# A change to a kernel

A Trainium2 kernel in raw Bass. Each change is traced through the code before it is run; then its result is given, and at the end why.

## The inputs

From the reference program:

~~~python
D_MODEL = 1024
BATCH = 1
SEQ = 512
DEPTH = 2
N_A_LAYERS = DEPTH // 2
N_B_LAYERS = DEPTH - N_A_LAYERS
CONV_WIDTH = 31
D_FF = 2816
FFN_CONV_WIDTH = 3
N_HEADS = 8
HEAD_DIM = 64
V_DIM = 2 * HEAD_DIM
Q_BLOCK = 128
EPS = 1e-6
NEG_INF = -1e30
kernel_name = "yoco_conformer_diffattn_convffn"
_drawn_inputs = setup_inputs
def setup_inputs(seed: int = 0) -> dict:
    key = jax.random.key(seed)
    ks = iter(jax.random.split(key, 40))
    def nrm(shape, scale):
        return jax.random.normal(next(ks), shape, jnp.float32) * scale
    def gain(shape):
        return 1.0 + 0.05 * jax.random.normal(next(ks), shape, jnp.float32)
    na, nbl, d = N_A_LAYERS, N_B_LAYERS, D_MODEL
    qk_width = N_HEADS * 2 * HEAD_DIM
    v_width = N_HEADS * V_DIM
    return {
        "x": nrm((BATCH, SEQ, d), 1.0),
        "conv_norm_g": gain((na, d)),
        "conv_pw1_w": nrm((na, d, 2 * d), d ** -0.5),
        "conv_pw1_b": nrm((na, 2 * d), 0.02),
        "conv_dw_w": nrm((na, CONV_WIDTH, d), CONV_WIDTH ** -0.5),
        "conv_dw_b": nrm((na, d), 0.02),
        "conv_ln_g": gain((na, d)),
        "conv_ln_b": nrm((na, d), 0.02),
        "conv_pw2_w": nrm((na, d, d), d ** -0.5),
        "conv_pw2_b": nrm((na, d), 0.02),
        "kv_norm_g": gain((d,)),
        "w_k": nrm((d, qk_width), d ** -0.5),
        "w_v": nrm((d, v_width), d ** -0.5),
        "k_norm_g": gain((HEAD_DIM,)),
        "attn_norm_g": gain((nbl, d)),
        "w_q": nrm((nbl, d, qk_width), d ** -0.5),
        "q_norm_g": gain((nbl, HEAD_DIM)),
        "lambda_q1": nrm((nbl, HEAD_DIM), 0.1),
        "lambda_k1": nrm((nbl, HEAD_DIM), 0.1),
        "lambda_q2": nrm((nbl, HEAD_DIM), 0.1),
        "lambda_k2": nrm((nbl, HEAD_DIM), 0.1),
        "subln_g": gain((nbl, V_DIM)),
        "w_o": nrm((nbl, v_width, d), v_width ** -0.5),
        "ffn_norm_g": gain((DEPTH, d)),
        "ffn_w_in": nrm((DEPTH, d, 2 * D_FF), d ** -0.5),
        "ffn_dw_w": nrm((DEPTH, FFN_CONV_WIDTH, 2 * D_FF), FFN_CONV_WIDTH ** -0.5),
        "ffn_dw_b": nrm((DEPTH, 2 * D_FF), 0.02),
        "ffn_w_out": nrm((DEPTH, D_FF, d), D_FF ** -0.5),
    }
def setup_inputs(seed=0):
    import zlib
    import numpy as np
    out = dict(_drawn_inputs(seed))
    spreads = {}
    factors = {'conv_ln_b': 2.674,
     'k_norm_g': 3.409,
     'attn_norm_g': 3.393,
     'q_norm_g': 2.799,
     'lambda_k1': 4.885,
     'lambda_q2': 5.458,
     'lambda_k2': 8.0,
     'ffn_dw_b': 2.812}
    for name, (base, spread) in spreads.items():
        noise = np.random.default_rng([zlib.crc32(name.encode()), seed]).standard_normal(out[name].shape)
        drawn = base * np.exp(spread * noise) if base else spread * noise
        out[name] = __import__('jax').numpy.asarray(drawn.astype(out[name].dtype))
    for name, factor in factors.items():
        out[name] = (out[name] * factor).astype(out[name].dtype)
    return out
~~~

## The kernel

This version passes the check below. Parts that the changes do not touch are left out, as marked.

~~~python
import math
from contextlib import ExitStack, contextmanager
import numpy as np
import concourse.bass as bass
from concourse import mybir
F32 = mybir.dt.float32
F32R = mybir.dt.float32r
BF16 = mybir.dt.bfloat16
ALU = mybir.AluOpType
ACT = mybir.ActivationFunctionType
AX_X = mybir.AxisListType.X
P = 128
D = 1024
SEQ = 512
KT = D // P
TB = SEQ // P
TAPS = 31
D_FF = 2816
FT = D_FF // P
FTAPS = 3
HEADS = 8
HD = 64
VD = 2 * HD
EPS = 1e-6
NEG = -1e30
LAM_INIT = 0.8 - 0.6 * math.exp(-0.3)
RING = 2
SLOT = KT * 2 * P
TILE0 = 2
GROUPS = HEADS // 2
CHUNKS = [KT, KT, FT - 2 * KT]
DVE_TILES = [0, 1, 2, 3]
PE_TILES = [4, 5, 6, 7]
PHASES = 2
FIRST_PARAMS = 3 * KT
WARM = 14
OFFSETS = (TAPS + 1) // PHASES
BAND = (TAPS + 2) * HD
HALF_SEQ = SEQ // PHASES
PHASE_COLS = HALF_SEQ + OFFSETS - 1
BANDS = PHASES * len(PE_TILES)
PARAM_WIDTHS = [
    ("conv_norm_g", KT), ("pw1_b", 2 * KT), ("dw_w", KT * TAPS), ("dw_b", KT), ("ln_g", KT), ("ln_b", KT),
    ("pw2_b", KT), ("kv_norm_g", KT), ("attn_norm_g", KT), ("ffn_norm_g", 2 * KT), ("ffn_dw_w", 2 * 2 * FT * FTAPS),
    ("ffn_dw_b", 2 * 2 * FT), ("k_norm_g", 1), ("q_norm_g", 1), ("subln_g", 1),
]
PARAM_AT = {}
N_PARAMS = 0
for _name, _width in PARAM_WIDTHS:
    PARAM_AT[_name] = N_PARAMS
    N_PARAMS += _width
def unit_plan():
    first, widths = {}, []
    def phase(name, count, width=SLOT):
        first[name] = len(widths)
        widths.extend([width] * count)
    def ffn(layer):
        for c, tiles in enumerate(CHUNKS):
            phase(("in", layer, c), tiles)
            phase(("out", layer, c), KT // 2, tiles * 2 * P)
# ... lines 61 to 68 left out
FIRST, WIDTHS, STARTS = unit_plan()
UNITS = len(WIDTHS)
SETS = [[3], [2, 0], [1]]
ORDER = [b for blocks in SETS for b in blocks]
PLACE = {b: ORDER.index(b) for b in ORDER}
SET_OF = {b: n for n, blocks in enumerate(SETS) for b in blocks}
COLUMN = {3: 0, 2: 0, 0: 3 * P, 1: 0}
TRI = {b: b * (b + 1) // 2 * P for b in ORDER}
def component(h, n, c):
    return 8 * h + 2 * PLACE[SETS[n][0]] + (c + 1) * len(SETS[n])
SLOTS = [["turn K"], [], ["turn C"], ["turn Q"], ["output"], ["score A"], ["norm output"], ["score B"],
         [], ["turn A", "turn output"], ["score C"], ["turn B"]]
LATE = ("turn C", "output", "norm output", "turn output")
LEAD = 20
WO_PAIRS = [2, 3, 0, 1]
PART = 5
HELD = 6
FILL = {q: [("part",) + divmod(n, PART) for n in (2 * q, 2 * q + 1)] for q in range(10)}
# ... lines 87 to 90 left out
PART_ADDED = {3: 0, 5: 1, 8: 2, 10: 3}
LETTER = {"A": 0, "B": 1, "C": 2}
# ... lines 93 to 105 left out
class Own:
    def __init__(self, engine, semaphore):
        self.engine, self.semaphore, self.base, self.count = engine, semaphore, 0, 0
    def mark(self, instruction):
        instruction.then_inc(self.semaphore, 1)
        self.count += 1
        return self.count
    def wait(self, count):
        self.engine.wait_ge(self.semaphore, self.base + count)
    @contextmanager
    def loop(self, times, each):
        before = self.base + self.count
        with self.engine.Fori(0, times) as i:
            self.base, self.count = before + each * i, 0
            yield i
            assert self.count == each, (self.count, each)
        self.base, self.count = before + each * times, 0
def trunk(nc, x_t, stream, params, lambdas, out_t):
    with ExitStack() as ctx:
        def sb(name, shape, dtype=F32):
            return ctx.enter_context(nc.sbuf_tensor(name, shape, dtype))
        def sem(name):
            return ctx.enter_context(nc.semaphore(name))
        HOME = 2048
        top = -(-nc.sbuf_base // HOME) * HOME
        def put(name, at, shape, dtype=F32):
            size = 2 if dtype == BF16 else 4
            end = at + -(-math.prod(shape[1:]) * size // 64) * 64
            return nc.alloc_sbuf_tensor_at(name, shape, dtype, offset=at)[(slice(None),) * len(shape)], end
        x, at = put("x", top, [P, KT, SEQ])
        xg_hi, at = put("xg_hi", at, [P, KT, SEQ], F32R)
        xg_lo, at = put("xg_lo", at, [P, KT, SEQ], F32R)
        w_raw, at = put("w_raw", at, [P, RING, SLOT])
        w_hi, at = put("w_hi", at, [P, RING, SLOT], F32R)
        w_lo, at = put("w_lo", at, [P, RING, SLOT], F32R)
        wo_hi = xg_hi.rearrange("p (j k) s -> p j (k s)", j=2)
        wo_lo = xg_lo.rearrange("p (j k) s -> p j (k s)", j=2)
        par, at = put("par", at, [P, N_PARAMS])
        ident, at = put("ident", at, [P, P])
        ones, at = put("ones", at, [P, P])
        ident16, at = put("ident16", at, [P, P], BF16)
        mask16, at = put("mask16", at, [P, P], BF16)
        small, at = put("small", at, [P, 128])
        conv_area = -(-at // HOME) * HOME
        at = conv_area
        act_hi, at = put("act_hi", at, [P, KT, SEQ], F32R)
# ... lines 152 to 172 left out
        sq, at = put("sq", area, [P, 2, SEQ])
        sq_sum, at = put("sq_sum", at, [P, SEQ])
        rs, at = put("rs", at, [P, SEQ])
        ms, own_area = put("ms", at, [P, SEQ])
        UP = SEQ + FTAPS - 1
        ffn_u, at = put("ffn_u", own_area, [P, 4, UP])
        ffn_t, at = put("ffn_t", at, [P, 4, SEQ])
        CP = SEQ + TAPS - 1
        conv_u, at = put("conv_u", conv_area, [P, KT, CP])
        u2, at = put("u2", at, [P, BANDS, PHASE_COLS])
        assert at <= area
        conv_a, at = put("conv_a", own_area, [P, 2, SEQ])
        conv_b, at = put("conv_b", at, [P, SEQ])
        conv_c, at = put("conv_c", at, [P, KT, SEQ])
        ln_sq, at = put("ln_sq", at, [P, 2, SEQ])
        band_sb, at = put("band_sb", at, [P, 2 * SLOT])
        zeros = band_sb[:, 2 * SLOT - BAND:2 * SLOT]
        neg_mean = conv_a[:, 0, :]
        lam_in, at = put("lam_in", at, [P, 4, HD])
        lam_prod, at = put("lam_prod", at, [P, 2, HD])
        v_hi, at = put("v_hi", area, [P, 2, TB, 2 * VD], F32R)
        v_lo, at = put("v_lo", at, [P, 2, TB, 2 * VD], F32R)
        k_sb, at = put("k_sb", at, [P, 2, TB, 2 * P])
        q_sb, at = put("q_sb", at, [P, 2, TB, 2 * P])
        kq_sq, at = put("kq_sq", at, [P, TB, 2 * P])
        kT_hi, at = put("kT_hi", at, [P, SEQ], F32R)
        kT_lo, at = put("kT_lo", at, [P, SEQ], F32R)
        qT_hi, at = put("qT_hi", at, [P, SEQ], F32R)
        qT_lo, at = put("qT_lo", at, [P, SEQ], F32R)
        dT_hi, at = put("dT_hi", at, [P, 10 * P], F32R)
        dT_lo, at = put("dT_lo", at, [P, 10 * P], F32R)
        prob, at = put("prob", at, [P, 2, 2, SEQ])
        o_sb, at = put("o_sb", at, [P, TB, VD])
        bank = [ctx.enter_context(nc.psum_tensor(f"bank{n}", [P, SEQ], F32)) for n in range(8)]
        CONV = (4, 5, 6)
        BIAS = 3
        VAR = 0
        band = nc.dram_tensor("band", (len(PE_TILES), P, BAND), F32, kind="Internal").ap()
        NORM = 7
        WO_LAST = (4, 5, 6, 2)
# ... lines 213 to 216 left out
        w_in = [sem(f"w_in{n}") for n in range(RING)]
# ... lines 218 to 222 left out
        w_lo_done = sem("w_lo_done")
        tiles = sem("tiles")
# ... lines 225 to 247 left out
        c_sig = sem("c_sig")
        c_u = sem("c_u")
        pad_done = sem("pad_done")
        c_tap = sem("c_tap")
        c_done = sem("c_done")
        zeros_set = sem("zeros_set")
        band_zero = [sem(f"band_zero{n}") for n in range(2)]
        band_set = sem("band_set")
        band_in = [sem(f"band_in{n}") for n in range(4)]
        band_used = sem("band_used")
        band_out = sem("band_out")
        u_split = sem("u_split")
        bias_summed = sem("bias_summed")
        bias_mm = sem("bias_mm")
        mean_mm = sem("mean_mm")
# ... lines 263 to 296 left out
        def p(name, n=0, width=1):
            at = PARAM_AT[name] + n
            return par[:, bass.ds(at, width)]
        gains = {"conv": ("conv_norm_g", 0), "ffn0": ("ffn_norm_g", 0), "kqv": None, "ffn1": ("ffn_norm_g", KT)}
        row_gain = {FIRST["kqv"] + 3 * g + u: ("kv_norm_g", "attn_norm_g", "kv_norm_g")[u]
                    for g in range(GROUPS) for u in range(3)}
        XG = {"conv": 0, "ffn0": KT, "kqv": 2 * KT, "ffn1": 3 * KT}
        SQ = XG
        def band_slot(n):
            return n if n < 2 else 2 + n % 2
        def band_home(n):
            return w_raw[:, n, 0:SLOT] if n < 2 else band_sb[:, (n % 2) * SLOT:(n % 2 + 1) * SLOT]
        def band_count(n):
            return 32 if n < 2 else 32 * (n // 2)
        block = ctx.enter_context(nc.Block())
        @block.sync
        def _(sp):
            sp.dma_start(par[:, 0:FIRST_PARAMS], params[:, 0:FIRST_PARAMS]).then_inc(par_in, 16)
            sp.dma_start(w_raw[:, 0, 0:SLOT // 2], stream[:, 0:SLOT // 2]).then_inc(w_first, 16)
            for k in range(KT):
                sp.dma_start(x[:, k, :], x_t[k * P:(k + 1) * P, :]).then_inc(x_in[k], 16)
                if k == 1:
                    sp.dma_start(w_raw[:, 0, SLOT // 2:SLOT], stream[:, SLOT // 2:SLOT]).then_inc(w_in[0], 16)
            sp.dma_start(w_raw[:, 1, :], stream[:, STARTS[1]:STARTS[2]]).then_inc(w_in[1], 16)
            sp.dma_start(par[:, FIRST_PARAMS:N_PARAMS], params[:, FIRST_PARAMS:N_PARAMS]).then_inc(par_rest, 16)
            sp.dma_start(lam_in, lambdas).then_inc(lam_in_sem, 16)
            def fill(tile):
                sp.dma_start(bass.AP(band.tensor, tile * P * BAND, [[BAND, P], [1, BAND]]), zeros).then_inc(band_zero[tile // 2], 16)
            def load_band(n):
                tile, h = divmod(n, 2)
                for r in range(PHASES):
                    sp.dma_start(band_home(n)[r * HD:(r + 1) * HD, :],
                                 bass.AP(band.tensor, (tile * P + h * HD) * BAND + r * HD, [[BAND, HD], [1, SLOT]])
                                 ).then_inc(band_in[band_slot(n)], 16)
            def scatter(pair):
                sp.wait_ge(band_zero[pair], 32)
                for i in (2 * pair, 2 * pair + 1):
                    for h in range(2):
                        sp.dma_start(bass.AP(band.tensor, (i * P + h * HD) * BAND + HD, [[BAND + 1, HD], [HD, TAPS]]),
                                     bass.AP(params.tensor, h * HD * N_PARAMS + PARAM_AT["dw_w"] + PE_TILES[i] * TAPS,
                                             [[N_PARAMS, HD], [1, TAPS]]),
                                     allow_slow_non_contiguous=True).then_inc(band_set, 16)
            sp.wait_ge(zeros_set, 1)
            for n in range(RING, KT, RING):
                for j in range(RING):
                    sp.wait_ge(w_lo_done, n + j - RING + 1)
                    sp.dma_start(w_raw[:, j, :], stream[:, STARTS[n + j]:STARTS[n + j + 1]]).then_inc(w_in[j], 16)
                if n == RING:
                    for tile in range(len(PE_TILES)):
                        fill(tile)
                else:
                    scatter((n - 2 * RING) // RING)
            sp.wait_ge(band_set, 32 * len(PE_TILES))
            for n in range(2):
                sp.wait_ge(w_lo_done, KT - RING + n + 1)
                load_band(n)
            load_band(2)
            load_band(3)
            for n in range(4, BANDS):
                if n in (4, 5):
                    sp.wait_ge(band_used, n - 3)
                    sp.dma_start(w_raw[:, n % 2, :], stream[:, STARTS[KT + n % 2]:STARTS[KT + n % 2 + 1]]).then_inc(w_in[n % 2], 16)
                sp.wait_ge(band_used, n - 1)
                load_band(n)
            n = KT + RING
            while n < UNITS:
                width = WIDTHS[n]
                count = 1
                while n + count < UNITS and WIDTHS[n + count] == width and n + count != FIRST["wo"]:
                    count += 1
                if n == FIRST["wo"]:
                    for u, pair in enumerate(WO_PAIRS):
                        sp.wait_ge(w_lo_done, n + u - RING + 1)
                        sp.dma_start(w_raw[:, u % RING, :], stream[:, STARTS[n + pair]:STARTS[n + pair + 1]]
                                     ).then_inc(w_in[u % RING], 16)
                    n += len(WO_PAIRS)
                    continue
                assert n % RING == 0 and count % RING == 0
                with sp.Fori(0, count // RING) as i:
                    for j in range(RING):
                        sp.wait_ge(w_lo_done, n + j - RING + 1 + RING * i)
                        sp.dma_start(w_raw[:, j, 0:width],
                                     stream[:, bass.ds(STARTS[n] + j * width + RING * width * i, width)]
                                     ).then_inc(w_in[j], 16)
                n += count
            for k in range(KT):
                sp.wait_ge(x_new, 3 * KT + k + 1)
                sp.dma_start(out_t[k * P:(k + 1) * P, :], x[:, k, :]).then_inc(out_s, 16)
            sp.wait_ge(out_s, 16 * KT)
        @block.gpsimd
        def _(pool):
            own = Own(pool, pool_own)
            own.mark(pool.memset(ident[:, :], 0.0))
            own.mark(pool.memset(ident16[:, :], 0.0))
            n = own.mark(pool.memset(mask16[:, :], 0.0))
            own.wait(n)
            pool.affine_select(out=ident[:, :], in_=ident[:, :], compare_op=ALU.not_equal, fill=1.0, base=0,
                               pattern=[[-1, P]], channel_multiplier=1).then_inc(const_ready, 1)
            pool.affine_select(out=ident16[:, :], in_=ident16[:, :], compare_op=ALU.not_equal, fill=1.0, base=0,
                               pattern=[[-1, P]], channel_multiplier=1).then_inc(const_ready, 1)
            pool.affine_select(out=mask16[:, :], in_=mask16[:, :], compare_op=ALU.is_ge, fill=NEG, base=0,
                               pattern=[[-1, P]], channel_multiplier=1).then_inc(const_ready, 1)
            pool.memset(half[:, :], -0.5).then_inc(const_ready, 1)
            pool.wait_ge(const_ready, 4)
            pool.memset(zeros, 0.0).then_inc(zeros_set, 1)
            def sum_squares(stage):
                at = SQ[stage]
                for k in range(KT):
                    pool.wait_ge(sq_done, at + k + 1)
                    if k == 0:
                        pool.tensor_copy(sq_sum, sq[:, k % 2, :]).then_inc(sq_added, 1)
                    else:
                        pool.wait_ge(sq_added, 2 + at + k)
                        pool.tensor_tensor(sq_sum, sq_sum, sq[:, k % 2, :], ALU.add).then_inc(sq_added, 1)
            def power(out, in_, shape):
                return pool.tensor_tensor(out, in_, half.broadcast_to(shape), ALU.pow)
            sum_squares("ffn0")
            sum_squares("kqv")
            def dense(g, q):
                if g == GROUPS or q % 2 == 0:
                    return
                q //= 2
                if q in (5, 8):
                    u = q // 8
                    pool.wait_ge(kq_summed, 2 * g + u + 1)
                    own.wait(own.mark(pool.tensor_scalar(kq_scale, stat, 1.0 / HD, EPS, ALU.mult, ALU.add)))
                    own.wait(own.mark(power(kq_scale, kq_scale, [P, 4 * TB])))
                    by_block = kq_scale.rearrange("p (b c) -> p b c", c=4)
                    pool.tensor_tensor(by_block, by_block, rs_t.rearrange("p (b c) -> p b c", c=1).broadcast_to([P, TB, 4]),
                                       ALU.mult).then_inc(kq_rooted, 1)
            def step(h, name):
                if name == "output":
                    pool.wait_ge(o_squared, h + 1)
                    own.wait(own.mark(pool.tensor_scalar(o_in, o_ms, 1.0 / VD, EPS, ALU.mult, ALU.add)))
                    own.wait(own.mark(power(o_in, o_in, [P, TB])))
                    pool.tensor_tensor(o_scale, o_in, inv[:, h % 2, :, 0], ALU.mult).then_inc(o_root, 1)
            attention_schedule(dense, step)
        @block.scalar
        def _(act):
            places = iter(range(92, 108))
            def fetch_table(function):
                at = next(places)
                act.activation(small[:, at:at + 1], eps, function)
            def split_weights(n, j):
                act.wait_ge(w_in[j], (n - j) * (16 // RING) + 16)
                act.wait_ge(tiles, TILE0 + 2 * n - 2)
                act.activation(w_hi[:, j, :], w_raw[:, j, :], ACT.Copy).then_inc(w_hi_done, 1)
            def split_gained(n, parts):
                j = n % RING
                if 0 in parts:
                    act.wait_ge(w_in[j], (n - j) * (16 // RING) + 16)
                    act.wait_ge(tiles, TILE0 + 2 * n - 2)
                for k in (2 * part + i for part in parts for i in range(2)):
                    cols = slice(k * 2 * P, (k + 1) * 2 * P)
                    got = act.activation(w_hi[:, j, cols], w_raw[:, j, cols], ACT.Copy, scale=p(row_gain[n], k))
                    if k % 2:
                        got.then_inc(w_hi_part, 1)
            def xg_tile(stage, k, square=True):
                scale = p(gains[stage][0], gains[stage][1] + k) if gains[stage] else 1.0
                act.activation(xg_hi[:, k, :], x[:, k, :], ACT.Copy, scale=scale).then_inc(xg_hi_done, 1)
                if square:
                    act.wait_ge(sq_added, SQ[stage] + k + 1)
                    act.activation(sq[:, k % 2, :], x[:, k, :], ACT.Square).then_inc(sq_done, 1)
            def mean_square(stage_n):
                if stage_n:
                    fetch_table(ACT.Sqrt)
                act.wait_ge(norm_mm, stage_n + 1)
                act.activation(ms, bank[NORM][:, :], ACT.Sqrt, bias=eps, scale=1.0 / D).then_inc(norm_ms, 1)
                fetch_table(ACT.Silu if stage_n else ACT.Sigmoid)
            act.wait_ge(dve_const, 1)
            fetch_table(ACT.Sqrt)
            act.wait_ge(w_first, 16)
            act.activation(w_hi[:, 0, 0:SLOT // 2], w_raw[:, 0, 0:SLOT // 2], ACT.Copy).then_inc(w_first_hi, 1)
            act.wait_ge(par_in, 16)
            def first_square(k):
                act.wait_ge(sq_added, SQ["conv"] + k + 1)
                act.activation(sq[:, k % 2, :], x[:, k, :], ACT.Square).then_inc(sq_done, 1)
            squares = {4: (0, 1), 5: (2,), 6: (3,)}
            for k in range(KT):
                act.wait_ge(x_in[k], 16)
                xg_tile("conv", k, square=False)
                if k == 1:
                    act.wait_ge(w_in[0], 16)
                    act.activation(w_hi[:, 0, SLOT // 2:SLOT], w_raw[:, 0, SLOT // 2:SLOT], ACT.Copy).then_inc(w_hi_done, 1)
                for n in squares.get(k, ()):
                    first_square(n)
# ... lines 483 to 488 left out
            for m in range(KT):
                act.wait_ge(c_g, m + 1)
                act.activation(conv_a[:, 1, :], conv_a[:, 1, :], ACT.Sigmoid, bias=p("pw1_b", KT + m)).then_inc(c_sig, 1)
                if 0 < m < KT - 2:
                    split_weights(m + 2, m % RING)
                act.wait_ge(c_u, m + 1)
                if m in PE_TILES:
                    act.wait_ge(pad_done, 1)
                    n = 2 * (m - PE_TILES[0])
                    for h in range(2):
                        for r in range(PHASES):
                            got = act.activation(u2[r * HD:(r + 1) * HD, n + h, :],
                                                 conv_u[h * HD:(h + 1) * HD, m, r:CP:PHASES], ACT.Copy)
                    got.then_inc(u_split, 1)
                else:
                    act.activation(conv_c[:, m, :], conv_u[:, m, 0:SEQ], ACT.Identity, bias=p("dw_b", m),
                                   scale=p("dw_w", m * TAPS)).then_inc(c_tap, 1)
            for n in range(BANDS):
                tile, h = divmod(n, 2)
                act.wait_ge(band_used, n + 1)
                for e in range(PHASES):
                    got = act.activation(conv_c[h * HD:(h + 1) * HD, PE_TILES[tile], e:SEQ:PHASES],
                                         bank[CONV[n % len(CONV)]][(1 - e) * HD:(2 - e) * HD, 0:HALF_SEQ], ACT.Copy)
                got.then_inc(band_out, 1)
                if n in (2, 3):
                    split_weights(KT + n % 2, n % 2)
            fetch_table(ACT.Sqrt)
            for k in range(KT):
                act.wait_ge(xc_done, k + 1)
                if k >= 2:
                    act.wait_ge(var_mm, k - 1)
                act.activation(ln_sq[:, k % 2, :], conv_c[:, k, :], ACT.Square).then_inc(xc_sq, 1)
            act.wait_ge(var_mm, KT)
            act.activation(ms, bank[VAR][:, :], ACT.Sqrt, bias=eps, scale=1.0 / D).then_inc(var_ms, 1)
            fetch_table(ACT.Silu)
            for k in range(KT):
# ... lines 525 to 527 left out
                act.wait_ge(y_s, k + 1)
                act.activation(act_hi[:, k, :], conv_c[:, k, :], ACT.Copy).then_inc(a_hi_done, 1)
            def residual_units(first, count, stage, ahead=1):
                for u in range(count):
# ... lines 532 to 544 left out
            def split_rest(j):
                n = FIRST["in", 1, 0] + j
                act.wait_ge(tiles, TILE0 + 2 * n - 2)
                act.activation(w_hi[:, j, PART * 2 * P:SLOT], w_raw[:, j, PART * 2 * P:SLOT], ACT.Copy).then_inc(w_hi_done, 1)
            def projection_end():
                for k in range(KT):
                    act.wait_ge(x_new, SQ["ffn1"] - KT + k + 1)
                    if k == 0:
                        act.wait_ge(tiles, TILE0 + 2 * FIRST["wo"] + 2)
                    xg_tile("ffn1", k)
                    if k == 2:
                        split_rest(0)
                split_rest(1)
# ... lines 558 to 639 left out
            def d_hi(h, n):
                act.wait_ge(dt_done, 3 * h + n + 1)
                for b in SETS[n]:
                    w = (b + 1) * P
                    got = act.activation(dT_hi[:, TRI[b]:TRI[b] + w], bank[6][:, COLUMN[b]:COLUMN[b] + w], ACT.Copy)
                got.then_inc(dT_h, 1)
            def exps(h, n):
                for c in range(2):
                    act.wait_ge(m_done, component(h, n, c))
                    for b in SETS[n]:
                        w = (b + 1) * P
                        act.activation(prob[:, n % 2, c, COLUMN[b]:COLUMN[b] + w], bank[4 + c][:, COLUMN[b]:COLUMN[b] + w],
                                       ACT.Exp, bias=neg_max[:, 2 * b + c:2 * b + c + 1],
                                       accum_out=prob_sum[:, 2 * b + c:2 * b + c + 1]).then_inc(e_done, 1)
            def step(h, name):
                if name == "turn K":
                    act.wait_ge(turned, 2 * h + 1)
                    act.activation(kT_hi[:, :], bank[7][:, :], ACT.Copy, scale=p("k_norm_g")).then_inc(turned_hi, 1)
                elif name == "turn Q":
                    act.wait_ge(turned, 2 * h + 2)
                    act.activation(qT_hi[:, :], bank[6][:, :], ACT.Copy, scale=gq8).then_inc(turned_hi, 1)
                elif name == "output":
                    act.wait_ge(o_done, h + 1)
# ... lines 663 to 666 left out
                elif name == "turn output":
                    act.wait_ge(oT_done, h + 1)
                    act.activation(act_hi[:, h, :], bank[7][:, :], ACT.Copy, scale=gsub).then_inc(oT_h, 1)
                elif name.startswith("score"):
                    exps(h, LETTER[name[-1]])
# ... lines 672 to 677 left out
        def _(dve):
            own = Own(dve, dve_own)
            sub = ALU.subtract
            def split_weights(n, j):
                dve.wait_ge(w_hi_done, n + 1)
                dve.tensor_tensor(w_lo[:, j, :], w_raw[:, j, :], w_hi[:, j, :].bitcast(F32), sub).then_inc(w_lo_done, 1)
            def split_gained(n, parts):
                j = n % RING
                for k in (2 * part + i for part in parts for i in range(2)):
                    cols = slice(k * 2 * P, (k + 1) * 2 * P)
                    dve.wait_ge(w_hi_part, 4 * (n - FIRST["kqv"]) + k // 2 + 1)
                    got = dve.scalar_tensor_tensor(out=w_lo[:, j, cols], in0=w_raw[:, j, cols], scalar=p(row_gain[n], k),
                                                   in1=w_hi[:, j, cols].bitcast(F32), op0=ALU.mult, op1=sub)
                if k == KT - 1:
                    got.then_inc(w_lo_done, 1)
            def xg_lo_tile(stage, k):
                scale = p(gains[stage][0], gains[stage][1] + k) if gains[stage] else 1.0
                dve.wait_ge(xg_hi_done, XG[stage] + k + 1)
                dve.scalar_tensor_tensor(out=xg_lo[:, k, :], in0=x[:, k, :], scalar=scale,
                                         in1=xg_hi[:, k, :].bitcast(F32), op0=ALU.mult, op1=sub).then_inc(xg_lo_done, 1)
            own.mark(dve.memset(ones[:, :], 1.0))
            dve.memset(conv_u[:, :, 0:TAPS - 1], 0.0).then_inc(pad_done, 1)
            n = own.mark(dve.memset(eps, EPS))
            own.wait(n)
            dve.sem_inc(banks_free, RING)
            dve.sem_inc(a_lo_done, 2)
            dve.sem_inc(sq_added, 2)
            dve.sem_inc(dve_const, 1)
            def first_weights(signal, cols):
                dve.wait_ge(signal, 1)
                return dve.tensor_tensor(w_lo[:, 0, cols], w_raw[:, 0, cols], w_hi[:, 0, cols].bitcast(F32), sub)
            first_weights(w_first_hi, slice(0, SLOT // 2)).then_inc(w_first_lo, 1)
            dve.wait_ge(par_in, 16)
            def add_square(stage, k):
                at = SQ[stage]
                dve.wait_ge(sq_done, at + k + 1)
                if k == 1:
                    dve.tensor_tensor(sq_sum, sq[:, 0, :], sq[:, 1, :], ALU.add).then_inc(sq_added, 2)
                else:
                    dve.wait_ge(sq_added, 2 + at + k)
                    dve.tensor_tensor(sq_sum, sq_sum, sq[:, k % 2, :], ALU.add).then_inc(sq_added, 1)
            for k in range(KT):
                dve.wait_ge(x_in[k], 16)
                xg_lo_tile("conv", k)
                if k == 1:
                    first_weights(w_hi_done, slice(SLOT // 2, SLOT)).then_inc(w_lo_done, 1)
                if 4 <= k < KT - 1:
                    add_square("conv", k - 3)
# ... lines 726 to 728 left out
            def inverse_root(n):
                dve.wait_ge(norm_ms, n)
                dve.reciprocal(rs, ms).then_inc(norm_rs, 1)
                dve.wait_ge(norm_rs, n)
# ... lines 733 to 847 left out
            def split_rest(j):
                dve.wait_ge(w_hi_done, FIRST["in", 1, 0] + j + 1)
                dve.tensor_tensor(w_lo[:, j, PART * 2 * P:SLOT], w_raw[:, j, PART * 2 * P:SLOT],
                                  w_hi[:, j, PART * 2 * P:SLOT].bitcast(F32), sub).then_inc(w_lo_done, 1)
# ... lines 852 to 975 left out
            def d_lo(h, n):
                dve.wait_ge(dT_h, 3 * h + n + 1)
                for b in SETS[n]:
                    w = (b + 1) * P
                    got = dve.tensor_tensor(dT_lo[:, TRI[b]:TRI[b] + w], bank[6][:, COLUMN[b]:COLUMN[b] + w],
                                            dT_hi[:, TRI[b]:TRI[b] + w].bitcast(F32), sub)
                got.then_inc(dT_l, 1)
            def maxima(h, n):
                for c in range(2):
                    dve.wait_ge(s_done, component(h, n, c))
                    for b in SETS[n]:
                        dve.tensor_reduce(neg_max[:, 2 * b + c:2 * b + c + 1],
                                          bank[4 + c][:, COLUMN[b]:COLUMN[b] + (b + 1) * P],
                                          AX_X, ALU.max, negate=True).then_inc(m_done, 1)
# ... lines 990 to 1043 left out
        def _(pe):
            def weights(w, j, k, m):
                return w[:, j, (k * 2 + m) * P:(k * 2 + m + 1) * P]
            def passes(out, j, m, k, hi, lo, first, last, whi=w_hi, wlo=w_lo):
                for s, (w, v) in enumerate(((whi, hi), (whi, lo), (wlo, hi))):
                    got = pe.matmul(out, weights(w, j, k, m), v[:, k, :], start=(k == first and s == 0),
                                    stop=(k == last and s == 2), skip_group_check=True)
                return got
            def begin(n):
                pe.wait_ge(w_lo_done, n + 1)
                pe.wait_ge(banks_free, n + 1)
            def unit(n, j, hi, lo, count, late=0, ready=None, between=None, at=None, begun=False, each=None):
# ... lines 1056 to 1065 left out
                for m, k in order:
# ... lines 1067 to 1069 left out
                    if k == count - 1:
                        got.then_inc(tiles, 1)
                    if between and (m, k) == (0, at):
                        between()
                    if each and m == 0:
                        each(k)
            def square_sum(stage_n):
                pe.wait_ge(sq_added, 2 + KT * (stage_n + 1))
                pe.matmul(bank[NORM][:, :], ones[:, :], sq_sum, start=True, stop=True).then_inc(norm_mm, 1)
            def square_add(k):
                pe.wait_ge(sq_done, SQ["ffn1"] + k + 1)
                pe.matmul(bank[NORM][:, :], ones[:, :], sq[:, k % 2, :], start=(k == 0), stop=(k == KT - 1),
                          skip_group_check=True).then_inc(norm_mm if k == KT - 1 else sq_added, 1)
            def xg_ready(stage):
                return lambda k: pe.wait_ge(xg_lo_done, XG[stage] + k + 1)
            pe.wait_ge(dve_const, 1)
            pe.wait_ge(const_ready, 4)
# ... lines 1087 to 1089 left out
            def first_ready(k):
                if k == KT // 2:
                    begin(0)
                xg_ready("conv")(k)
            unit(0, 0, xg_hi, xg_lo, KT, 4, first_ready, begun=True)
            unit(1, 1, xg_hi, xg_lo, KT, between=lambda: square_sum(0), at=1)
            with pe.Fori(1, KT // 2) as i:
                for j in range(2):
                    unit(2 * i + j, j, xg_hi, xg_lo, KT)
            def mean(m, start=False, stop=False):
                return pe.matmul(bank[NORM][:, :], ones[:, :], conv_c[:, m, :], start=start, stop=stop, skip_group_check=True)
            for n in range(BANDS):
                tile, h = divmod(n, 2)
                pe.wait_ge(u_split, tile + 1)
                pe.wait_ge(band_in[band_slot(n)], band_count(n))
                if n >= len(CONV):
                    pe.wait_ge(band_out, n - len(CONV) + 1)
                for o in range(OFFSETS):
                    got = pe.matmul(bank[CONV[n % len(CONV)]][:, 0:HALF_SEQ], band_home(n)[:, o * P:(o + 1) * P],
                                    u2[:, n, o:o + HALF_SEQ], start=o == 0, stop=o == OFFSETS - 1, skip_group_check=True)
                got.then_inc(band_used, 1)
                if n == 1:
                    pe.wait_ge(bias_summed, 1)
                    pe.wait_ge(banks_free, RING + KT)
                    pe.matmul(bank[BIAS][:, 0:1], ones[:, :], dw_b_sum, start=True, stop=True,
                              skip_group_check=True).then_inc(bias_mm, 1)
                if h == 1:
                    if tile < len(DVE_TILES) - 1:
                        pe.wait_ge(c_done, tile + 1)
                        mean(DVE_TILES[tile], start=tile == 0)
                    if tile:
                        pe.wait_ge(band_out, 2 * tile)
                        mean(PE_TILES[tile - 1])
            pe.wait_ge(c_done, len(DVE_TILES))
            mean(DVE_TILES[-1])
            pe.wait_ge(band_out, BANDS)
            mean(PE_TILES[-1], stop=True).then_inc(mean_mm, 1)
            for k in range(KT):
                pe.wait_ge(xc_sq, k + 1)
                pe.matmul(bank[VAR][:, :], ones[:, :], ln_sq[:, k % 2, :], start=k == 0, stop=k == KT - 1).then_inc(var_mm, 1)
            def residual_units(first, hi, lo, count, late, ready):
                unit(first, 0, hi, lo, count, late, ready)
                unit(first + 1, 1, hi, lo, count)
                unit(first + 2, 0, hi, lo, count)
                unit(first + 3, 1, hi, lo, count)
# ... lines 1135 to 1153 left out
            def dense(g, q):
                if g == GROUPS:
                    for kind, tile, k in FILL.get(q, []):
# ... lines 1157 to 1163 left out
                        elif kind == "held":
                            if k == 0:
                                pe.wait_ge(part_added, tile + 1)
                                pe.wait_ge(w_lo_done, FIRST["wo"] + RING + tile // 2 + 1)
                            passes(bank[tile][:, :], tile // 2, tile % 2, k, act_hi, act_lo, 0, KT - 1, wo_hi, wo_lo)
# ... lines 1169 to 1194 left out
            def turn(h, n):
                pe.wait_ge(d_done, 4 * h + PLACE[SETS[n][-1]] + 1)
                for b in SETS[n]:
                    for k in range(b + 1):
                        at = COLUMN[b] + k * P
                        got = pe.transpose(bank[6][:, at:at + P], prob[:, n % 2, 0, at:at + P], ident[:, :])
                got.then_inc(dt_done, 1)
# ... lines 1202 to 1204 left out
                def block(c, b):
                    return bank[4 + c][:, COLUMN[b]:COLUMN[b] + (b + 1) * P]
# ... lines 1207 to 1278 left out
def column_tiles(v):
    return v.reshape(-1, P).T
def unit_block(w, rows, columns):
    w = w[rows[0] * P:(rows[0] + rows[1]) * P]
    w = np.concatenate([w[:, c * P:(c + 1) * P] for c in columns], axis=1)
    return w.reshape(rows[1], P, 2 * P).transpose(1, 0, 2).reshape(P, rows[1] * 2 * P)
# ... lines 1285 to 1287 left out
    def ffn(layer):
        done = 0
        for tiles in CHUNKS:
            blocks.extend(unit_block(i["ffn_w_in"][layer], (0, KT), (done + t, FT + done + t)) for t in range(tiles))
            blocks.extend(unit_block(i["ffn_w_out"][layer], (done, tiles), c) for c in pairs)
            done += tiles
# ... lines 1294 to 1296 left out
    blocks.extend(unit_block(w, (0, KT), c) for c in pairs for w in (i["w_k"], i["w_q"][0], i["w_v"]))
# ... lines 1298 to 1300 left out
def kernel(**inputs):
# ... lines 1302 to 1305 left out
    params = np.concatenate([
        column_tiles(i["conv_norm_g"]), column_tiles(i["conv_pw1_b"]),
        i["conv_dw_w"][0].reshape(TAPS, KT, P).transpose(2, 1, 0).reshape(P, KT * TAPS),
        column_tiles(i["conv_dw_b"]), column_tiles(i["conv_ln_g"]), column_tiles(i["conv_ln_b"]),
        column_tiles(i["conv_pw2_b"]), column_tiles(i["kv_norm_g"]), column_tiles(i["attn_norm_g"]),
        column_tiles(i["ffn_norm_g"]),
# ... lines 1312 to 1322 left out
    args = [nc.dram_tensor(n, a.shape, F32, kind="ExternalInput").ap() for n, a in arrays.items()]
    out = nc.dram_tensor("out_t", (D, SEQ), F32, kind="ExternalOutput").ap()
    trunk(nc, *args, out)
    got = _run(nc, [arrays], core_ids=[0]).results[0]["out_t"]
    return np.ascontiguousarray(got.T).reshape(1, SEQ, D)
~~~

## The check

Each version is built for the chip and then run in the instruction-level simulator with its race detector on. The run must end, and the outputs must be finite and agree with the reference within bounds. A version can fail by a data race, a semaphore race, a deadlock, NaN or inf, wrong values, a read of memory that it has not written, or a refusal by the build. The simulator fills memory that was never written with NaN and refuses most reads of bytes that still belong to an earlier tile.

## Change 1, to the kernel above

~~~diff
--- before.py
+++ after.py
@@ -29,16 +29,23 @@
 TILE0 = 2
 GROUPS = HEADS // 2
 CHUNKS = [KT, KT, FT - 2 * KT]
-DVE_TILES = [0, 1, 2, 3]
-PE_TILES = [4, 5, 6, 7]
-PHASES = 2
+DVE_TILES = [0, 1, 2]
+PE_TILES = [3, 4, 5, 6, 7]
+PHASES = 4
+CH = P // PHASES
+OFFSETS = (TAPS + PHASES - 2) // PHASES + 1
+BAND_COLS = OFFSETS * P
+BAND = (OFFSETS * PHASES + PHASES - 1) * CH
+PHASE_SEQ = SEQ // PHASES
+PHASE_COLS = PHASE_SEQ + OFFSETS - 1
+BANDS = PHASES * len(PE_TILES)
 FIRST_PARAMS = 3 * KT
 WARM = 14
-OFFSETS = (TAPS + 1) // PHASES
-BAND = (TAPS + 2) * HD
-HALF_SEQ = SEQ // PHASES
-PHASE_COLS = HALF_SEQ + OFFSETS - 1
-BANDS = PHASES * len(PE_TILES)
+RAW_BANDS = 3
+SB_BANDS = 3
+XG_BANDS = 7
+BAND_LOADS = 1
+HOMES = RAW_BANDS + SB_BANDS + XG_BANDS
 PARAM_WIDTHS = [
     ("conv_norm_g", KT), ("pw1_b", 2 * KT), ("dw_w", KT * TAPS), ("dw_b", KT), ("ln_g", KT), ("ln_b", KT),
     ("pw2_b", KT), ("kv_norm_g", KT), ("attn_norm_g", KT), ("ffn_norm_g", 2 * KT), ("ffn_dw_w", 2 * 2 * FT * FTAPS),
@@ -133,6 +140,7 @@
             end = at + -(-math.prod(shape[1:]) * size // 64) * 64
             return nc.alloc_sbuf_tensor_at(name, shape, dtype, offset=at)[(slice(None),) * len(shape)], end
         x, at = put("x", top, [P, KT, SEQ])
+        xg_band, _ = put("xg_band", at, [P, XG_BANDS * BAND_COLS])
         xg_hi, at = put("xg_hi", at, [P, KT, SEQ], F32R)
         xg_lo, at = put("xg_lo", at, [P, KT, SEQ], F32R)
         w_raw, at = put("w_raw", at, [P, RING, SLOT])
@@ -185,8 +193,8 @@
         conv_b, at = put("conv_b", at, [P, SEQ])
         conv_c, at = put("conv_c", at, [P, KT, SEQ])
         ln_sq, at = put("ln_sq", at, [P, 2, SEQ])
-        band_sb, at = put("band_sb", at, [P, 2 * SLOT])
-        zeros = band_sb[:, 2 * SLOT - BAND:2 * SLOT]
+        band_sb, at = put("band_sb", at, [P, SB_BANDS * BAND_COLS])
+        zeros = band_sb[:, SB_BANDS * BAND_COLS - BAND:SB_BANDS * BAND_COLS]
         neg_mean = conv_a[:, 0, :]
         lam_in, at = put("lam_in", at, [P, 4, HD])
         lam_prod, at = put("lam_prod", at, [P, 2, HD])
@@ -251,9 +259,9 @@
         c_tap = sem("c_tap")
         c_done = sem("c_done")
         zeros_set = sem("zeros_set")
-        band_zero = [sem(f"band_zero{n}") for n in range(2)]
+        band_zero = [sem(f"band_zero{n}") for n in range(len(PE_TILES))]
         band_set = sem("band_set")
-        band_in = [sem(f"band_in{n}") for n in range(4)]
+        band_in = [sem(f"band_in{n}") for n in range(HOMES)]
         band_used = sem("band_used")
         band_out = sem("band_out")
         u_split = sem("u_split")
@@ -303,11 +311,18 @@
         XG = {"conv": 0, "ffn0": KT, "kqv": 2 * KT, "ffn1": 3 * KT}
         SQ = XG
         def band_slot(n):
-            return n if n < 2 else 2 + n % 2
+            return n if n < HOMES else n - HOMES + RAW_BANDS
         def band_home(n):
-            return w_raw[:, n, 0:SLOT] if n < 2 else band_sb[:, (n % 2) * SLOT:(n % 2 + 1) * SLOT]
+            at = band_slot(n)
+            if at < RAW_BANDS:
+                home = w_raw.rearrange("p j c -> p (j c)")
+            elif at < RAW_BANDS + SB_BANDS:
+                home, at = band_sb, at - RAW_BANDS
+            else:
+                home, at = xg_band, at - RAW_BANDS - SB_BANDS
+            return home[:, at * BAND_COLS:(at + 1) * BAND_COLS]
         def band_count(n):
-            return 32 if n < 2 else 32 * (n // 2)
+            return 16 * BAND_LOADS * (n // HOMES + 1)
         block = ctx.enter_context(nc.Block())
         @block.sync
         def _(sp):
@@ -321,21 +336,18 @@
             sp.dma_start(par[:, FIRST_PARAMS:N_PARAMS], params[:, FIRST_PARAMS:N_PARAMS]).then_inc(par_rest, 16)
             sp.dma_start(lam_in, lambdas).then_inc(lam_in_sem, 16)
             def fill(tile):
-                sp.dma_start(bass.AP(band.tensor, tile * P * BAND, [[BAND, P], [1, BAND]]), zeros).then_inc(band_zero[tile // 2], 16)
+                sp.dma_start(bass.AP(band.tensor, tile * P * BAND, [[BAND, P], [1, BAND]]), zeros).then_inc(band_zero[tile], 16)
             def load_band(n):
-                tile, h = divmod(n, 2)
-                for r in range(PHASES):
-                    sp.dma_start(band_home(n)[r * HD:(r + 1) * HD, :],
-                                 bass.AP(band.tensor, (tile * P + h * HD) * BAND + r * HD, [[BAND, HD], [1, SLOT]])
-                                 ).then_inc(band_in[band_slot(n)], 16)
-            def scatter(pair):
-                sp.wait_ge(band_zero[pair], 32)
-                for i in (2 * pair, 2 * pair + 1):
-                    for h in range(2):
-                        sp.dma_start(bass.AP(band.tensor, (i * P + h * HD) * BAND + HD, [[BAND + 1, HD], [HD, TAPS]]),
-                                     bass.AP(params.tensor, h * HD * N_PARAMS + PARAM_AT["dw_w"] + PE_TILES[i] * TAPS,
-                                             [[N_PARAMS, HD], [1, TAPS]]),
-                                     allow_slow_non_contiguous=True).then_inc(band_set, 16)
+                sp.dma_start(band_home(n), bass.AP(band.tensor, n * CH * BAND, [[CH, PHASES], [BAND, CH], [1, BAND_COLS]])
+                             ).then_inc(band_in[band_slot(n)], 16)
+            def scatter(tile):
+                sp.wait_ge(band_zero[tile], 16)
+                for g in range(PHASES):
+                    sp.dma_start(bass.AP(band.tensor, (tile * PHASES + g) * CH * BAND + (PHASES - 1) * CH,
+                                         [[BAND + 1, CH], [CH, TAPS]]),
+                                 bass.AP(params.tensor, g * CH * N_PARAMS + PARAM_AT["dw_w"] + PE_TILES[tile] * TAPS,
+                                         [[N_PARAMS, CH], [1, TAPS]]),
+                                 allow_slow_non_contiguous=True).then_inc(band_set, 16)
             sp.wait_ge(zeros_set, 1)
             for n in range(RING, KT, RING):
                 for j in range(RING):
@@ -345,18 +357,23 @@
                     for tile in range(len(PE_TILES)):
                         fill(tile)
                 else:
-                    scatter((n - 2 * RING) // RING)
-            sp.wait_ge(band_set, 32 * len(PE_TILES))
-            for n in range(2):
-                sp.wait_ge(w_lo_done, KT - RING + n + 1)
+                    for tile in range(len(PE_TILES))[n - 2 * RING:n - RING]:
+                        scatter(tile)
+            scatter(len(PE_TILES) - 1)
+            sp.wait_ge(band_set, 16 * BANDS)
+            for n in range(RAW_BANDS):
+                sp.wait_ge(w_lo_done, KT - RING + 1 if n == 0 else KT)
                 load_band(n)
-            load_band(2)
-            load_band(3)
-            for n in range(4, BANDS):
-                if n in (4, 5):
-                    sp.wait_ge(band_used, n - 3)
-                    sp.dma_start(w_raw[:, n % 2, :], stream[:, STARTS[KT + n % 2]:STARTS[KT + n % 2 + 1]]).then_inc(w_in[n % 2], 16)
-                sp.wait_ge(band_used, n - 1)
+            for n in range(RAW_BANDS, RAW_BANDS + SB_BANDS):
+                load_band(n)
+            sp.wait_ge(tiles, TILE0 + 2 * KT)
+            for n in range(RAW_BANDS + SB_BANDS, HOMES):
+                load_band(n)
+            for j in range(RING):
+                sp.wait_ge(band_used, 2 + j)
+                sp.dma_start(w_raw[:, j, :], stream[:, STARTS[KT + j]:STARTS[KT + j + 1]]).then_inc(w_in[j], 16)
+            for n in range(HOMES, BANDS):
+                sp.wait_ge(band_used, band_slot(n) + 1)
                 load_band(n)
             n = KT + RING
             while n < UNITS:
@@ -493,24 +510,24 @@
                     split_weights(m + 2, m % RING)
                 act.wait_ge(c_u, m + 1)
                 if m in PE_TILES:
-                    act.wait_ge(pad_done, 1)
-                    n = 2 * (m - PE_TILES[0])
-                    for h in range(2):
+                    act.wait_ge(pad_done, 2)
+                    n = PHASES * (m - PE_TILES[0])
+                    for g in range(PHASES):
                         for r in range(PHASES):
-                            got = act.activation(u2[r * HD:(r + 1) * HD, n + h, :],
-                                                 conv_u[h * HD:(h + 1) * HD, m, r:CP:PHASES], ACT.Copy)
+                            at = conv_u[g * CH:(g + 1) * CH, m, r:CP:PHASES]
+                            got = act.activation(u2[r * CH:(r + 1) * CH, n + g, 0:at.shape[-1]], at, ACT.Copy)
                     got.then_inc(u_split, 1)
                 else:
                     act.activation(conv_c[:, m, :], conv_u[:, m, 0:SEQ], ACT.Identity, bias=p("dw_b", m),
                                    scale=p("dw_w", m * TAPS)).then_inc(c_tap, 1)
             for n in range(BANDS):
-                tile, h = divmod(n, 2)
+                tile, g = divmod(n, PHASES)
                 act.wait_ge(band_used, n + 1)
                 for e in range(PHASES):
-                    got = act.activation(conv_c[h * HD:(h + 1) * HD, PE_TILES[tile], e:SEQ:PHASES],
-                                         bank[CONV[n % len(CONV)]][(1 - e) * HD:(2 - e) * HD, 0:HALF_SEQ], ACT.Copy)
+                    got = act.activation(conv_c[g * CH:(g + 1) * CH, PE_TILES[tile], e:SEQ:PHASES],
+                                         bank[CONV[n % len(CONV)]][(PHASES - 1 - e) * CH:(PHASES - e) * CH, 0:PHASE_SEQ], ACT.Copy)
                 got.then_inc(band_out, 1)
-                if n in (2, 3):
+                if n in (8, 11):
                     split_weights(KT + n % 2, n % 2)
             fetch_table(ACT.Sqrt)
             for k in range(KT):
@@ -696,7 +713,8 @@
                 dve.scalar_tensor_tensor(out=xg_lo[:, k, :], in0=x[:, k, :], scalar=scale,
                                          in1=xg_hi[:, k, :].bitcast(F32), op0=ALU.mult, op1=sub).then_inc(xg_lo_done, 1)
             own.mark(dve.memset(ones[:, :], 1.0))
-            dve.memset(conv_u[:, :, 0:TAPS - 1], 0.0).then_inc(pad_done, 1)
+            own.mark(dve.memset(u2[:, :, PHASE_COLS - 1:PHASE_COLS], 0.0))
+            dve.memset(conv_u[:, :, 0:TAPS - 1], 0.0).then_inc(pad_done, 2)
             n = own.mark(dve.memset(eps, EPS))
             own.wait(n)
             dve.sem_inc(banks_free, RING)
@@ -1099,29 +1117,28 @@
             def mean(m, start=False, stop=False):
                 return pe.matmul(bank[NORM][:, :], ones[:, :], conv_c[:, m, :], start=start, stop=stop, skip_group_check=True)
             for n in range(BANDS):
-                tile, h = divmod(n, 2)
+                tile, g = divmod(n, PHASES)
                 pe.wait_ge(u_split, tile + 1)
                 pe.wait_ge(band_in[band_slot(n)], band_count(n))
                 if n >= len(CONV):
                     pe.wait_ge(band_out, n - len(CONV) + 1)
                 for o in range(OFFSETS):
-                    got = pe.matmul(bank[CONV[n % len(CONV)]][:, 0:HALF_SEQ], band_home(n)[:, o * P:(o + 1) * P],
-                                    u2[:, n, o:o + HALF_SEQ], start=o == 0, stop=o == OFFSETS - 1, skip_group_check=True)
+                    got = pe.matmul(bank[CONV[n % len(CONV)]][:, 0:PHASE_SEQ],
+                                    band_home(n)[:, o * P:(o + 1) * P], u2[:, n, o:o + PHASE_SEQ],
+                                    start=o == 0, stop=o == OFFSETS - 1, skip_group_check=True)
                 got.then_inc(band_used, 1)
-                if n == 1:
+                if n == 5:
                     pe.wait_ge(bias_summed, 1)
                     pe.wait_ge(banks_free, RING + KT)
                     pe.matmul(bank[BIAS][:, 0:1], ones[:, :], dw_b_sum, start=True, stop=True,
                               skip_group_check=True).then_inc(bias_mm, 1)
-                if h == 1:
-                    if tile < len(DVE_TILES) - 1:
-                        pe.wait_ge(c_done, tile + 1)
-                        mean(DVE_TILES[tile], start=tile == 0)
+                if g == PHASES - 1:
+                    for k in {0: (0,), 1: (1,), 3: (2,)}.get(tile, ()):
+                        pe.wait_ge(c_done, k + 1)
+                        mean(k, start=k == 0)
                     if tile:
-                        pe.wait_ge(band_out, 2 * tile)
+                        pe.wait_ge(band_out, PHASES * tile)
                         mean(PE_TILES[tile - 1])
-            pe.wait_ge(c_done, len(DVE_TILES))
-            mean(DVE_TILES[-1])
             pe.wait_ge(band_out, BANDS)
             mean(PE_TILES[-1], stop=True).then_inc(mean_mm, 1)
             for k in range(KT):
~~~

### Trace

1. Hunks in order.
- Constants: `PE_TILES` 3..7, `PHASES`=4, `CH`=32, `OFFSETS`=33//4+1=9, `BAND_COLS`=1152, `BAND`=39·32=1248, `PHASE_SEQ`=128, `PHASE_COLS`=136, `BANDS`=20, `HOMES`=13.
- `xg_band`: new F32 tensor [128, 8064] at the address of `xg_hi`.
- `band_sb` [128, 3456]; `zeros` its last 1248 columns.
- `band_zero` ×5, `band_in` ×13.
- `band_slot`, `band_home`, `band_count` rewritten.
- SP: `fill`, `load_band` (one DMA), `scatter` per tile, new load order and waits on `w_lo_done`, `tiles`, `band_used`.
- ACT: `pad_done` 2, 16 copies into `u2` per tile, four copies out of banks 4–6, `split_weights` at n=8, 11.
- DVE: memset of `u2` column 135, `pad_done` by 2.
- PE: nine matmuls per band, bias matmul at n=5, `mean` order.

2. Band geometry. `scatter` writes tap t of channel c at row c, column 96+c+32t; largest 96+31+960=1087<1248. `load_band(n)` gives partition (r,c) columns 32r..32r+1151; largest 1247, inside the row. Element (o,e',c') is nonzero for c'=c, t=r+4o+e'-3. With e=3-e', t=r+4o-e, and `u2` holds position 4(s+o)+r, which equals (4s+e)+t. Output phase e sits at partitions (3-e)·32, as the ACT copy reads. Tap 30 at e=3 needs r+4o=33: o=8, r=1, covered. The convolution is right. The source has leading dim 4, so by the Trainium skill (DMA: Bandwidth & Descriptors) it uses at most four engines, and the semaphore still totals 16.

3. `u2` columns. CP=542: `r:CP:4` has 136, 136, 135, 135 elements. PE reads up to column 8+127=135. For r=2,3 that column comes from the DVE memset, so it is written and zero. ACT rewrites it for r=0,1. The memset marks only `dve_own`; DVE executes `own.wait(n)` with n=3 before `sem_inc(dve_const, 1)`, and ACT begins with `wait_ge(dve_const, 1)`. That orders memset before ACT copy, and `u_split` carries it to PE. `pad_done` has one increment, 0→2, and the wait is for 2. Partition starts are 0/32/64/96 with 32 partitions each.

4. Space. `u2` grows from 8·271·4=8672 to 20·136·4=10880 bytes; `area` is left out, so `assert at <= area` cannot be summed. `band_sb` shrinks 16384→13824. `xg_band` is 32256 bytes within the 32768 of `xg_hi`+`xg_lo`. Semaphores grow by 12; the declarations are partly left out.

5. SP scatter counts. n=2: five fills. n=4: `range(5)[0:2]`; n=6: `[2:4]`; then tile 4. Twenty DMAs give `band_set`=320=16·20. Each scatter follows `band_zero[tile]`≥16, so all fills have read `zeros` before any band lands in `band_sb`.

6. Homes in `w_raw` (flat 4096). Band 0: 0..1151, ring slot 0, after `w_lo_done`≥7 (unit 6 split). Band 1: 1152..2303 spans both slots, band 2: 2304..3455; both after ≥8. Refill j=0 (0..2047) waits `band_used`≥2, bands 0 and 1 consumed; j=1 waits ≥3, bands 1 and 2 consumed. Both overwrites are closed by those waits. `split_weights` at n=8 gives (8,0), at n=11 gives (9,1), in order.

7. Homes in `xg_band`, bands 6..12. `sp.wait_ge(tiles, TILE0 + 2 * KT)` is 18. `unit` raises `tiles` per m at its last k, two per unit; `split_weights(n)` waiting `2+2n-2` for unit n-2 matches base 2 (unit u done at 2u+4). So 18 means unit 7 has finished reading `xg_hi`/`xg_lo`. Later rewrites of `xg_hi` follow the layer norm, downstream of `mean_mm`, after all band matmuls. Each home is written under the name `xg_band` before PE reads it, behind `band_in`. No deadlock here: unit 7 needs nothing that SP issues later.

8. The reloads, `for n in range(13, 20)`. `band_slot(n)`=n-10: 13→3, 15→5, 16→6, 19→9. SP waits `band_used`≥slot+1, the first tenant's consumption, which closes the overwrite. `band_count`: 16 for n<13, 32 for 13..19. Values match the two DMAs per semaphore. Can the wait for 16 be met by the second DMA? It is issued only after `band_used`≥slot+1, which follows PE's wait for 16. Ordered.

9. Progress. SP issues bands 0..12, waits `band_used` 2, 3, then 4..10; PE needs band n≥13 only after using n-10. ACT's split at n=8 needs `w_in[0]` (issued after `band_used`≥2) and `tiles`≥16: met. PE at n=5 waits `bias_summed` and `banks_free`≥10, raised in left-out DVE lines. `c_done` 1, 2, 3 are waited at n=3, 7, 15, raised by `convolve`, left out. ACT raises `c_tap` for m=0,1,2 only, matching `DVE_TILES`. Whether DVE's order depends on literal tile counts cannot be seen.

10. ACT main loop against PE. At m=3 ACT now does 16 copies and `u_split`=1; `split_weights(m+2)` for m=1..5 precedes them and needs only SP's ring loop, whose waits are `w_lo_done` and `band_zero`. PE reaches bands after unit 7, with `u_split` tile+1 up to 5 at m=7. No cycle among printed lines.

11. PSUM. Banks 4,5,6 rotate; reuse waits `band_out`≥n-2, raised on the last of four copies; ScalarE's queue is strict FIFO per the Trainium skill (PSUM — Partial Sum Buffer). The three earlier copies carry no increment, the same shape as before with one more pair; the bank is released by the last reader in the queue. Each group opens with `start=o == 0`. Bank 3: the bias matmul still waits `banks_free`≥10.

12. `mean` into bank 7. Order: n=3 mean(0, start); n=7 mean(1), then `band_out`≥4, mean(3); n=11 `band_out`≥8, mean(4); n=15 mean(2), mean(5); n=19 `band_out`≥16, mean(6); end `band_out`≥20, mean(7, stop). All eight tiles once. The removed trailing `c_done` wait is replaced by `c_done`≥3 at n=15. At n=7, `band_out`≥4 needs `band_used`≥4: met.

13. The bias of PE tiles. ACT's band copies add no `dw_b`; it enters through `dw_b_sum` and later left-out DVE lines. Tile 3 moves from the path with `bias=p("dw_b", m)` to the path without. The diff touches none of those lines, so they are right only if written in terms of `PE_TILES` or `DVE_TILES`; they are left out and the printed lines show no fault.

14. Dtype aliasing. `xg_band` is F32, DMA source F32, no cast on the SP queue. The matmul has F32 on both operands, N=128, within a bank.

15. Weighing. No printed line gives a certain fault. The riskiest new access is the DMA into `xg_band` over `xg_hi`/`xg_lo`, closed by `sp.wait_ge(tiles, TILE0 + 2 * KT)`; next is the memset of `u2` column 135, closed by `own.wait(n)` and `dve_const`. Open risks lie in unseen lines: the `u2` assert, the semaphore total, DVE's handling of three tiles and the bias. The forecast is a pass.

Verdict before the run: it passes the check (chance of passing: 62 in 100).

### Result

The version passed the check.

## Why change 1 passed

A near version failed with a data race:

~~~text
PsumBankConflict: PSUM bank conflict (core 0): Activation READ(bank4) and the earlier PE WRITE(bank4) both use PSUM bank 4, partitions 96-127, and nothing orders them: the earlier instruction is PE instruction #425 and engine Activation is only synchronized with PE instructions through #408.
Prior Instruction I-5298 :  PE Matmult out=[dt.float32@bank4_set+256:[[512, 128], [1, 128]]] in=[dt.float32@u2_71_set+279:[[2720, 128], [1, 128]], dt.float32@w_raw_53_set+3200:[[4096, 128], [1, 128]]] start_tensor_calc=False stop_tensor_calc=False tile_size=(128, 128) tile_position=(0, 0) 
[cut]
~~~

From that version to this one:

~~~diff
--- before.py
+++ after.py
@@ -45,5 +45,5 @@
 SB_BANDS = 3
 XG_BANDS = 7
-BAND_LOADS = PHASES
+BAND_LOADS = 1
 HOMES = RAW_BANDS + SB_BANDS + XG_BANDS
 PARAM_WIDTHS = [
@@ -339,8 +339,6 @@
                 sp.dma_start(bass.AP(band.tensor, tile * P * BAND, [[BAND, P], [1, BAND]]), zeros).then_inc(band_zero[tile], 16)
             def load_band(n):
-                for r in range(PHASES):
-                    sp.dma_start(band_home(n)[r * CH:(r + 1) * CH, :],
-                                 bass.AP(band.tensor, n * CH * BAND + r * CH, [[BAND, CH], [1, BAND_COLS]])
-                                 ).then_inc(band_in[band_slot(n)], 16)
+                sp.dma_start(band_home(n), bass.AP(band.tensor, n * CH * BAND, [[CH, PHASES], [BAND, CH], [1, BAND_COLS]])
+                             ).then_inc(band_in[band_slot(n)], 16)
             def scatter(tile):
                 sp.wait_ge(band_zero[tile], 16)
@@ -528,6 +526,5 @@
                 for e in range(PHASES):
                     got = act.activation(conv_c[g * CH:(g + 1) * CH, PE_TILES[tile], e:SEQ:PHASES],
-                                         bank[CONV[tile % len(CONV)]][(PHASES - 1 - e) * CH:(PHASES - e) * CH,
-                                                                      g * PHASE_SEQ:(g + 1) * PHASE_SEQ], ACT.Copy)
+                                         bank[CONV[n % len(CONV)]][(PHASES - 1 - e) * CH:(PHASES - e) * CH, 0:PHASE_SEQ], ACT.Copy)
                 got.then_inc(band_out, 1)
                 if n in (8, 11):
@@ -1124,8 +1121,8 @@
                 pe.wait_ge(u_split, tile + 1)
                 pe.wait_ge(band_in[band_slot(n)], band_count(n))
-                if tile >= len(CONV):
-                    pe.wait_ge(band_out, PHASES * (tile - len(CONV)) + g + 1)
+                if n >= len(CONV):
+                    pe.wait_ge(band_out, n - len(CONV) + 1)
                 for o in range(OFFSETS):
-                    got = pe.matmul(bank[CONV[tile % len(CONV)]][:, g * PHASE_SEQ:(g + 1) * PHASE_SEQ],
+                    got = pe.matmul(bank[CONV[n % len(CONV)]][:, 0:PHASE_SEQ],
                                     band_home(n)[:, o * P:(o + 1) * P], u2[:, n, o:o + PHASE_SEQ],
                                     start=o == 0, stop=o == OFFSETS - 1, skip_group_check=True)
~~~

The tightest place is the hand-over of banks 4, 5, 6 between the band matmuls and ScalarE's copies. The rule comes from the Trainium skill (PSUM — Partial Sum Buffer): two engines on one bank and quadrant collide even at disjoint columns. The message applies the same rule.

In this version band n uses `bank[CONV[n % len(CONV)]]`, and ScalarE reads it after `act.wait_ge(band_used, n + 1)`. Bands n+1 and n+2 go to the other two banks. Band n+3 is held by `pe.wait_ge(band_out, n - len(CONV) + 1)`.

The near version used `bank[CONV[tile % len(CONV)]]` with columns `g * PHASE_SEQ`, and waited only `if tile >= len(CONV)`. Bands 0 to 3 therefore shared bank 4 with no `band_out` wait. I-5298 is band 2 at o=7: output offset 256 = 2·128, `u2` offset 279 = 2·136+7, `w_raw` offset 3200 = 2·1152+7·128. From #408 to #425 is 17 = 9+8 matmuls, so #408 is likely band 0's last matmul. The reader is then likely band 0's e=0 copy, on partitions 96-127, released by `band_used` ≥ 1 while PE still wrote that bank.

Behaviour on a chip: not run.

The trace in hindsight. One clause is false: step 10 says that `split_weights(m+2)` needs only SP's ring loop, but it also has `act.wait_ge(tiles, TILE0 + 2 * n - 2)`, which waits for PE's unit m; among the printed lines this adds no cycle. Step 11 decided it: the banks rotate by n and reuse waits `band_out` ≥ n-2. It did not set band n's read against the write of band n+1, and step 15 ranked the `xg_band` load as riskiest, where the near version's failure points to the banks. Step 7 inferred the base 2 of `tiles` from another wait. Steps 4, 9 and 13 rested on left-out lines. For the simulator, the pass settles the `u2` assert, the 12 added semaphores, DVE's three tiles and the bias of tile 3. Releasing a bank on the last of four copies rested on ScalarE's queue order; on a chip, not run.

To carry over. When a change shrinks a matmul output so that several fit in one PSUM bank, check which bank PE writes while another engine reads the previous result. Disjoint columns do not separate them; here one bank per band and a wait on the reader's semaphore before reuse do.
